# A change to a kernel

A Trainium2 kernel in Tile. Each change is traced through the code before it is run; then its result is given, and at the end why.

## The inputs

From the reference program:

~~~python
D_MODEL = 1024
BATCH = 1
SEQ = 1024
DEPTH = 2
N_A = DEPTH // 2
N_B = DEPTH - N_A
MEM_LEN = 256
MEM_HEADS = 4
MEM_DH = D_MODEL // (2 * MEM_HEADS)
MEM_WIDTH = MEM_HEADS * MEM_DH
GLA_HEADS = 4
GLA_DV = D_MODEL // (2 * GLA_HEADS)
GLA_DK = GLA_DV // 2
GLA_QK = GLA_HEADS * GLA_DK
GLA_V = GLA_HEADS * GLA_DV
GLA_RANK = 16
GLA_TAU = 16.0
GLA_CHUNK = 64
NSA_HEADS = 8
NSA_GROUPS = 2
NSA_HPG = NSA_HEADS // NSA_GROUPS
NSA_DH = D_MODEL // (2 * NSA_HEADS)
NSA_WIDTH = NSA_HEADS * NSA_DH
KV_WIDTH = NSA_GROUPS * NSA_DH
CMP_BLOCK = 32
CMP_STRIDE = 16
CMP_HIDDEN = 256
SEL_BLOCK = 64
SEL_TOPN = 16
WINDOW = 512
Q_BLOCK = 128
FFN_DIM = ((8 * D_MODEL // 3 + 127) // 128) * 128
CONV_WIDTH = 3
EPS = 1e-6
A_PROJ = 2 * GLA_QK + 2 * GLA_V + GLA_RANK + MEM_WIDTH
B_PROJ = NSA_WIDTH + 3 * NSA_HEADS + MEM_WIDTH
SHARED_KV_PROJ = 6 * KV_WIDTH
kernel_name = 'yoco_gla_nsa_hybrid'
F32 = jnp.float32
~~~

The reference program's inputs, by name, type and shape:

~~~text
x: float32 [1, 1024, 1024]
mem: float32 [1, 256, 1024]
g_mix: float32 [2, 1024]
g_ffn: float32 [2, 1024]
g_mem: float32 [2, 1024]
w_mem_kv: float32 [2, 1024, 1024]
w_up: float32 [2, 1024, 5632]
conv_w: float32 [2, 3, 2816]
conv_b: float32 [2, 2816]
w_down: float32 [2, 2816, 1024]
a_w_in: float32 [1, 1024, 2064]
a_w_alpha: float32 [1, 16, 256]
a_b_alpha: float32 [1, 256]
a_g_head: float32 [1, 128]
a_w_out: float32 [1, 1024, 1024]
g_kv: float32 [1024]
w_kv: float32 [1024, 768]
pe_k: float32 [32, 64]
pe_v: float32 [32, 64]
w_ck1: float32 [2048, 256]
w_ck2: float32 [256, 64]
w_cv1: float32 [2048, 256]
w_cv2: float32 [256, 64]
b_w_in: float32 [1, 1024, 1048]
b_w_out: float32 [1, 1024, 1024]
g_final: float32 [1024]
~~~

## The kernel

This version passes the check below. Parts that the changes do not touch are left out, as marked.

~~~python
from contextlib import ExitStack
import concourse.bass as bass
import concourse.tile as tile
from concourse import mybir
from concourse._compat import with_exitstack
F32 = mybir.dt.float32
F32R = mybir.dt.float32r
U8 = mybir.dt.uint8
AF = mybir.ActivationFunctionType
ALU = mybir.AluOpType
AX = mybir.AxisListType
P = 128
# ... lines 13 to 19 left out
LEVELS = (64, 32, 16, 8, 4, 2, 1)
# ... lines 21 to 27 left out
def kernel_body(
# ... lines 29 to 39 left out
    a_w: bass.AP,
    a_wv: bass.AP,
    a_walr: bass.AP,
    w_alpha: bass.AP,
    a_wo: bass.AP,
    kv_w: bass.AP,
    kv_v: bass.AP,
    pe: bass.AP,
    w_c1: bass.AP,
    w_c2: bass.AP,
    b_w: bass.AP,
    b_wo: bass.AP,
    out: bass.AP,
):
    nc = tc.nc
    cp = ctx.enter_context(tc.tile_pool(name="cp", bufs=1))
    wp = ctx.enter_context(tc.tile_pool(name="wp", bufs=1))
    sp = ctx.enter_context(tc.tile_pool(name="sp", bufs=4))
    pp = ctx.enter_context(tc.tile_pool(name="pp", bufs=8, space=bass.MemoryType.PSUM))
    dp = ctx.enter_context(tc.tile_pool(name="dp", bufs=1, space=bass.MemoryType.DRAM))
    count = [0]
    def nm(s):
        count[0] += 1
        return f"{s}_{count[0]}"
    def U(dt=F32, s="u"):
        return wp.tile([P, HT], dt, tag="u", name=nm(s), bufs=14)
    def V(dt=F32, s="v"):
        return wp.tile([P, 2 * HT], dt, tag="v", name=nm(s), bufs=32)
    def PS(s="ps"):
        return pp.tile([P, HT], F32, tag="ps", name=nm(s))
    def S(shape, dt=F32, s="s", bufs=4):
        return sp.tile(list(shape), dt, tag=s, name=nm(s), bufs=bufs)
    def f(t):
        return t.bitcast(F32)
    def hs(half):
        return slice(half * HT, (half + 1) * HT)
    def blend(*gens):
        live = [[0.0, total, g] for g, total in gens]
        while live:
            it = min(live, key=lambda e: e[0] / e[1])
            try:
                y = next(it[2])
            except StopIteration:
                live.remove(it)
                continue
            it[0] += y
            yield y
    def weave(*gens):
        drain(blend(*gens))
    def later(t, g):
        yield t
        yield from g
    def drain(g):
        for _ in g:
            pass
    def take(g, n):
        for _, y in zip(range(n), g):
            yield y
    mm = nc.tensor.matmul
    cs = cp.tile([P, C_ALL], F32, name="cs")
    idu = cp.tile([P, 2 * P], F32, name="idu")
    ident = idu[:, K_ID : K_ID + P]
    umat = idu[:, K_U : K_U + P]
    ones = U(s="ones")
    nc.vector.memset(ones[:, :P], 1.0 / D)
    nc.vector.memset(ones[:, P : 2 * P], 1.0 / P)
    on_dr, on_hr = (cp.tile([P, P], F32R, name=s) for s in ("on_dr", "on_hr"))
    for t, c in ((on_dr, 0), (on_hr, P)):
        nc.gpsimd.tensor_copy(t, ones[:, c : c + P])
    on_d = f(on_dr)
    epsc = cp.tile([P, 1], F32, name="epsc")
    nc.vector.memset(epsc, EPS)
    onec = cp.tile([P, 1], F32, name="onec")
    nc.vector.memset(onec, 1.0)
    LN_EXP = "natural_log_exp_and_others"
    nc.scalar.preload_act_table_set(LN_EXP)
    def follow(n, after, reason):
        tc.add_manual_dep(
            n.ins,
            after.ins.name,
            mybir.DependencyInfo(mybir.DependencyClass.NoSync, mybir.DependencyReason.DATA),
# ... lines 121 to 127 stand in the diff
    def col(c):
        return cs[:, c : c + 1]
    def wrl(s, n=1024):
        return wp.tile([P, n], F32R, tag="wrl", name=nm(s), bufs=6)
    def wraw(src, n=1024, s="w", gain=None):
        raw = wp.tile([P, n], F32, tag="raw", name=nm(s), bufs=4)
        nc.sync.dma_start(raw, src)
        if gain is not None:
            scaled(raw, *gain)
        return raw
    def scaled(raw, c, k, eng=None):
        rv = raw.rearrange("p (k c) -> p k c", k=k)
        g = cs[:, c : c + k].unsqueeze(2).broadcast_to(list(rv.shape))
        (eng or nc.vector).tensor_tensor(rv, rv, g, ALU.mult)
    def wload(src, n=1024, s="w", gain=None):
        return wsplit(wraw(src, n, s, gain), n, s)
    def wsplit(raw, n=1024, s="w"):
        wr, wl = wrl(s + "r", n), wrl(s + "l", n)
        split_act[0] = nc.scalar.activation(wr, raw, AF.Copy)
        split_low[0] = nc.vector.tensor_tensor(wl, raw, f(wr), ALU.subtract)
        return wr, wl
    split_act = [None]
    split_low = [None]
    down_act = [None]
    def kc(t):
        return t.rearrange("p (k c) -> p k c", k=KT)
    def wtile(src, s="w", gain=None, eng=None):
        wr, wl = wload(src, n=src.shape[-1], s=s, gain=None if gain is None else (gain, KT, eng))
        return tuple(t.rearrange("p (k c) -> p k c", c=P) for t in (wr, wl))
    def projg(ps, w, h):
        wr, wl = w
        n = len(h)
        for k in range(n):
            hr, hl = h[k]
            mm(ps, wr[:, k, :], hr, start=(k == 0), stop=False)
            mm(ps, wr[:, k, :], hl, start=False, stop=False)
            mm(ps, wl[:, k, :], hr, start=False, stop=(k == n - 1))
            if k % 2 == 1:
                yield 1.3
    def proj(ps, w, h):
        drain(projg(ps, w, h))
    def ahead_of(makers):
        nxt = makers[0]()
        for make in makers[1:] + [lambda: None]:
            now, nxt = nxt, make()
            yield now
    def packed(src, n, s, gain=None, eng=None):
        raw = S([P, 256], s="praw", bufs=1)[:, : KT * n]
        (eng or nc.gpsimd).dma_start(raw, src)
        if gain is not None:
            scaled(raw, gain, KT)
        w = wrl(s)
        nc.gpsimd.memset(f(w), 0.0)
        rv = raw.rearrange("p (k c) -> p k c", k=KT)
        wv = kc(w)
        nc.scalar.activation(wv[:, :, 0:n], rv, AF.Copy)
        nc.vector.tensor_tensor(wv[:, :, 32 : 32 + n], rv, f(w).rearrange("p (k c) -> p k c", k=KT)[:, :, 0:n], ALU.subtract)
        return wv
    def packed_proj(ps, w, h):
        for k in range(KT):
            hr, hl = h[k]
            mm(ps, w[:, k, :], hr, start=(k == 0), stop=False)
            mm(ps, w[:, k, :], hl, start=False, stop=(k == KT - 1))
    def rl_into(r, l, src, scale=None, chain=None):
        if scale is None:
            a = nc.scalar.activation(r, src, AF.Copy)
            b = nc.vector.tensor_tensor(l, src, f(r), ALU.subtract)
        else:
            a = nc.scalar.activation(r, src, AF.Copy, scale=scale)
            b = nc.vector.scalar_tensor_tensor(l, src, scale, f(r), ALU.mult, ALU.subtract)
        if chain is not None:
            for n, op in enumerate((a, b)):
                if chain[n] is not None:
                    follow(op, chain[n], "order")
                chain[n] = op
        return a
    def rl(src, scale=None, s="rl"):
        t = V(F32R, s)
        r, l = t[:, :HT], t[:, HT:]
        rl_into(r, l, src, scale)
        return r, l
    root = [None]
    def inv_rms(ms, n, y=None, a=None):
        y = U(s="rs") if y is None else y
        a = U(s="rt") if a is None else a
# ... lines 213 to 215 left out
        nc.vector.scalar_tensor_tensor(a[:, :n], ms, EPS, a[:, :n], ALU.add, ALU.mult)
        nc.vector.tensor_scalar(a[:, :n], a[:, :n], -0.5, 1.5, ALU.mult, ALU.add)
        nc.vector.tensor_tensor(y[:, :n], y[:, :n], a[:, :n], ALU.mult)
        return y
    class Norm:
# ... lines 221 to 225 left out
        def square(self, xt, s):
            t = U(s=s)[:, : self.w]
            a = nc.scalar.activation(t, xt, AF.Square)
            if self.past is not None:
                follow(a, self.past, "order")
            return t
        def add(self, xt):
            j = self.n % 2
            self.n += 1
            if self.acc[j] is None:
# ... lines 236 to 267 left out
    def gained(get, rs, gc, h, odd=(1, 3, 5, 7)):
        for k in range(KT):
            hf = U(s="hf")
            eng = nc.gpsimd if k in odd else nc.vector
            eng.tensor_tensor(hf, get(k), rs, ALU.mult)
            h.append(rl(hf, None if gc is None else col(gc + k), s="h"))
            yield 1.0
    def normed(norm, get, gc, h):
        yield from gained(get, norm.done(), gc, h)
    def reload(src, half, eng=None):
        def get(k):
            t = U(s="xre")
            (eng or nc.sync).dma_start(t, src[k, :, hs(half)])
            return t
        return get
    class MemKV:
        def __init__(self, l):
            self.l = l
        def load(self, eng):
            self.w0 = wraw(w_mk[self.l, 0], s="wmk")
            if self.l == 0:
                self.xm = [U(s="mem") for _ in range(4)]
            else:
                two = [V(s="mem") for _ in range(2)]
# ... lines 292 to 297 left out
        def prepare(self):
            M = 256
            for j in range(4):
                t = V(F32R, "mh")
                for i in range(2):
                    c = col(C_MEM + 8 * self.l + 2 * j + i)
                    r, lo = t[:, i * M : (i + 1) * M], t[:, HT + i * M : HT + (i + 1) * M]
                    rl_into(r, lo, self.xm[j][:, i * M : (i + 1) * M], c)
# ... lines 306 to 326 left out
        def project(self):
# ... lines 328 to 331 left out
            for j in range(2):
                ps = PS("mk")
                pk.append(ps)
                for i in range(2):
                    w = tuple(kc(t) for t in wsplit(self.w0, s="wmk")) if i + j == 0 else wtile(w_mk[l, 2 * j + i], "wmk")
# ... lines 337 to 343 left out
            for j in range(2):
                t = U(s="mkf")
                nc.vector.tensor_tensor(
                    t.rearrange("p (i m) -> p i m", i=2), pk[j].rearrange("p (i m) -> p i m", i=2), rsb, ALU.mult
                )
                self.K.append(rl(t, s="mK"))
            pv = [PS("mv") for _ in range(2)]
            for k2 in range(4):
                wr, wl = wload(w_mv[l, k2], s="wmv")
                for i in range(2):
                    k = 2 * k2 + i
# ... lines 355 to 373 left out
    class MemHead:
        def __init__(self, mkv, hd, half):
            self.mkv, self.hd, self.half = mkv, hd, half
        def query(self, w, h, rs):
# ... lines 378 to 380 left out
            nc.vector.scalar_tensor_tensor(t, pq, -(P**-0.5), rs, ALU.mult, ALU.mult)
# ... lines 382 to 384 left out
            rl_into(*self.q, t, None, ends)
            query_low.append(ends[1])
        def scores(self):
# ... lines 388 to 418 left out
            for t in range(4):
                sl = slice(t * M, (t + 1) * M)
                nc.vector.tensor_scalar(pt[:, sl], pt[:, sl], rc[:, t : t + 1], None, ALU.mult)
# ... lines 422 to 444 left out
    class Attend:
        def __init__(self, n):
            self.heads = []
            order = [("scores", 0), ("scores", 1)]
            for i in range(n):
                order.append(("turn", i))
                if i + 2 < n:
                    order += [("scores", i + 2), ("value", i)]
            self.order = order + [("value", i) for i in range(n - 2, n)]
        def step(self):
            if self.order and self.order[0][1] < len(self.heads):
                what, i = self.order.pop(0)
                getattr(self.heads[i], what)()
        def rest(self):
            while self.order:
                self.step()
                yield 1.2
    def mem_query(mkv, jobs, att, rs, gain=None):
        tiles = ahead_of([lambda wsrc=wsrc: wtile(wsrc, "wmq", gain) for _, wsrc, _ in jobs])
        for (hd, _, hh), w in zip(jobs, tiles):
# ... lines 465 to 468 left out
    def beside(dense, att, first, every):
        for n, y in enumerate(dense):
            yield y
            if n >= first and (n - first) % every == 0 and att.order:
# ... lines 473 to 475 left out
    def om_prep(half, om, have=()):
        get = reload(om_d, half)
        for k in range(KT):
            om.append(rl(have[k] if k < len(have) else get(k), s="om"))
            yield 1.0
    def out_proj(wsrc, half, xsrc, norm, om):
        def weight(m):
            w = wtile(wsrc[m], "wo")
            if wsrc is a_wo and half == 0 and m == 1:
                follow(split_low[0], query_low[6], "order")
            return w
        for m, w in enumerate(ahead_of([lambda m=m: weight(m) for m in range(KT)])):
            if xs[m] is None:
# ... lines 489 to 491 left out
            ps = PS("op")
            yield from projg(ps, w, om)
            nc.vector.tensor_tensor(xv, ps, xv, ALU.add)
            norm.add(xv)
            nc.scalar.dma_start(x_r[m, :, hs(half)], xv)
    def second_half(op, wsrc, xsrc, nn, gc):
        om = []
        def prep():
            yield 6.0
            yield from om_prep(1, om)
        weave((op, 5.2 * KT), (prep(), 10.0 + 6.0))
        B = {}
        weave(
            (out_proj(wsrc, 1, xsrc, nn[1], om), 41.0),
            (blocks0(nn[0], gc, B), 20.0),
        )
        return B, blocks1(nn[1], gc, B)
    def scaled_x(half, rs, gc, ks_):
        for k in ks_:
            xv = xs[k][:, hs(half)]
            nc.vector.scalar_tensor_tensor(xv, xv, col(gc + k), rs, ALU.mult, ALU.mult)
    def blocks0(norm, gc, B):
        yield 4.0
        rs = norm.done(True)
        yield 1.0
        for r, ks_ in ((1, (0, 1, 2, 3)), (2, (4, 5, 6, 7))):
            B[r] = []
            for k in ks_:
                scaled_x(0, rs, gc, (k,))
                B[r].append(rl(xs[k][:, hs(0)], s="B"))
                yield 2.0
    def blocks1(norm, gc, B):
        rs = norm.done()
        yield "norm"
        lo, hi = xs[:4], xs[4:]
        a, b = hs(0), hs(1)
        tt = nc.vector.tensor_tensor
        for r in (7, 6, 5, 4, 3):
            B[r] = []
        for j in range(4):
            scaled_x(1, rs, gc, (j, 4 + j))
            nc.sync.dma_start(h_d[j], hi[j][:, b])
            tt(lo[j][:, b], hi[j][:, b], lo[j][:, b], ALU.subtract)
            tt(lo[j][:, a], lo[j][:, b], lo[j][:, a], ALU.add)
            B[6].append(rl(lo[j][:, a], s="B"))
        for j in range(4):
            B[7].append(rl(lo[j][:, b], s="B"))
        past = yield "67"
        for j in range(4):
            for op in (
                tt(lo[j][:, b], hi[j][:, b], lo[j][:, a], ALU.subtract),
                tt(hi[j][:, a], hi[j][:, a], lo[j][:, a], ALU.subtract),
            ):
                follow(op, past, "order")
            B[5].append(rl(lo[j][:, b], s="B"))
        yield "5"
        for j in range(4):
            B[4].append(rl(hi[j][:, a], s="B"))
        yield "4"
        for j in range(4):
            t = U(s="hre")
            nc.sync.dma_start(t, h_d[j])
            B[3].append(rl(t, s="B"))
        yield "3"
    wal = cp.tile([65, 256], F32, name="wal")
    umask = cp.tile([P, len(LEVELS), 64], U8, name="umask")
    ind = cp.tile([P, 2], F32, name="ind")
    nc.vector.memset(ind, 0.0)
    for p in range(2):
        nc.vector.memset(ind[p * 64 : p * 64 + 64, p : p + 1], 1.0)
    head_gain = cp.tile([P, 1], F32, name="head_gain")
    def mix_a():
        mkv = MemKV(0)
        state = [None]
        def stats(half, h=None):
            n = Norm()
            chain = [None, None]
            tvs = []
            if half == 0:
                cg = S([P, KT], s="cg", bufs=1)
# ... lines 572 to 586 stand in the diff
            for k2, tv in enumerate(tvs):
                for i in range(2):
                    if h is not None:
                        k = 2 * k2 + i
# ... lines 591 to 598 stand in the diff
                    n.past = split_act[0]
                for i in range(2):
                    n.add(tv[:, i, :])
                    yield 0.5
            yield 2.0
            rs[half] = n.done(half == 1)
            rst[half] = n.by_token()
            yield 1.0
        def second_x(h):
            get = reload(x, 1, nc.gpsimd)
            for k in range(KT):
                h.append(rl(get(k), col(C_MIX + k), s="h"))
                yield 1.0
        def qkv_a(half, h, eng=None):
            kt, qt = V(s="gk"), V(s="gq")
            def evac(ps, q, hp):
                t = (kt, qt)[q]
                src, sc = (a.rearrange("p (c t) -> p c t", c=4) for a in (ps, rs[half]))
                dst = t.rearrange("p (c h t) -> p c h t", c=4, h=2)[:, :, hp, :]
                nc.vector.scalar_tensor_tensor(dst, src, (1.0, 0.125)[q], sc, ALU.mult, ALU.mult)
            late = []
            if w0:
                ws = [tuple(kc(t) for t in w) for w in w0]
                pair = [PS("qk") for _ in range(2)]
                for steps in (((0, 0), (1, 0)), ((0, 1), (1, 1))) + tuple(((k, 0), (k, 1)) for k in range(2, KT)):
                    for k, m in steps:
                        hr, hl = h[k]
                        wr, wl = ws[m]
                        mm(pair[m], wr[:, k, :], hr, start=(k == 0), stop=False)
                        mm(pair[m], wr[:, k, :], hl, start=False, stop=False)
                        mm(pair[m], wl[:, k, :], hr, start=False, stop=(k == KT - 1))
                    yield 1.3
                late += [(pair[m], 0, m) for m in range(2)]
            for q in range(1 if w0 else 0, 2):
                for hp in range(2):
                    w = wtile(a_w[2 * (1 - q) + hp], "wqk")
                    ps = PS("qk")
                    yield from projg(ps, w, h)
                    late.append((ps, q, hp))
                    if len(late) > 1 and rs[half] is not None:
                        evac(*late.pop(0))
            while late:
                evac(*late.pop(0))
            wq = packed(a_walr, 16, "walr", eng=eng)
            pa = PS("alr")
            packed_proj(pa, wq, h)
            aT = U(s="aT")
            nc.vector.tensor_tensor(aT[0:64, :], pa[0:64, :], rs[half][0:64, :], ALU.mult)
            nc.gpsimd.memset(aT[64:65, :], 1.0)
            yield 3.5
            g = gla(half, kt, qt, vts[half], aT, srs[half])
            self_out.append(g)
            yield from blend((values(half, h), 21.0), (take(g, (0, 9)[half]), 6.0))
        def values(half, h):
            pv = [PS("gv") for _ in range(4)]
            for k2 in range(4):
                wr, wl = wload(a_wv[k2], s="wv")
                for i in range(2):
                    k = 2 * k2 + i
                    r = wr[:, hs(i)]
                    lo = wl[:, hs(i)]
                    for c in range(4):
                        hr, hl = h[k][0][:, c * P : (c + 1) * P], h[k][1][:, c * P : (c + 1) * P]
                        mm(pv[c], hr, r, start=(k == 0), stop=False)
                        mm(pv[c], hr, lo, start=False, stop=False)
                        mm(pv[c], hl, r, start=False, stop=(k == KT - 1))
                        for _ in range(2):
                            if between:
                                between.pop(0)()
                    if half == 1:
                        yield 2.6
                if half == 0:
                    yield 5.2
            for c2 in range(2):
                v = V(s="vt")
                for i in range(2):
                    c = 2 * c2 + i
                    nc.scalar.activation(v[:, hs(i)], pv[c], AF.Copy, scale=rst[half][:, c : c + 1])
                    vts[half].append(v[:, hs(i)])
        def gate_weight(half, r):
            w = wtile(a_w[4 + r], "wr")
            if half == 0 and r == 0:
                gate_low[0] = split_low[0]
                for op in third_level:
                    follow(op, gate_low[0], "order")
            return w
        def gate_gen(half, h, sr, w0=None):
            srv = [V(s="sr") for _ in range(2)]
            def weight(r):
                return w0 if r == 0 and w0 is not None else gate_weight(half, r)
            for r, w in enumerate(ahead_of([lambda r=r: weight(r) for r in range(4)])):
# ... lines 690 to 692 left out
                nc.vector.tensor_tensor(s, ps, rs[half], ALU.mult)
# ... lines 694 to 697 left out
        gate_low, third_level = [None], []
        between = []
        def blocks(t, n):
            return t.rearrange("p (k n) -> p k n", n=n)
        def gla(half, kt, qt, vt, aT, sr):
            if half == 0:
                nc.vector.tensor_scalar(head_gain, col(C_HEAD), -0.5, None, ALU.mult)
            A = [V(s="A") for _ in range(2)]
            qk = V(s="gqk")
            nc.vector.tensor_tensor(qk, kt, qt, ALU.mult)
            la = V(s="la")
            e = V(s="ge")
            pd = None
            def sums(o):
                mm(pd[:, 2 * o : 2 * o + 2], qk[:, o * P : (o + 1) * P], ind, start=True, stop=True)
            def diagonal():
                dd = S([P, 16], s="dd", bufs=2)
                nc.scalar.activation(dd, pd[:, 0:16], AF.Copy)
                for j in range(2):
                    nc.vector.tensor_tensor(
                        blocks(A[j], P),
                        ident.unsqueeze(1).broadcast_to([P, 8, P]),
                        dd[:, 8 * j : 8 * j + 8].unsqueeze(2).broadcast_to([P, 8, P]),
                        ALU.mult,
                    )
            for j in range(2):
                pz = PS("z")
                for c in range(2):
                    o = (2 * j + c) * P
                    mm(pz[:, c * 256 : (c + 1) * 256], aT[0:65, o : o + P], wal, start=True, stop=True)
                ej = e[:, hs(j)]
                nc.scalar.activation(ej, pz, AF.Abs)
                nc.scalar.activation(ej, ej, AF.Exp, scale=-1.0)
                nc.scalar.activation(ej, ej, AF.Ln, bias=onec)
                nc.vector.scalar_tensor_tensor(la[:, hs(j)], pz, 0.0, ej, ALU.min, ALU.subtract)
                if half == 1 and j == 1:
                    pd = PS("diag")
                    between.extend([lambda o=o: sums(o) for o in range(8)])
                yield (0.9, (0.05, 0.75)[j])[half]
            if half == 0:
                pd = PS("diag")
                for o in range(8):
                    sums(o)
                diagonal()
                yield 0.9
            else:
                while between:
                    yield 0.1
            b = V(s="b")
            for j in range(2):
                pb = PS("b")
                for i in range(4):
                    o = j * HT + i * P
                    mm(pb[:, i * P : (i + 1) * P], la[:, o : o + P], umat, start=True, stop=True)
                nc.scalar.activation(b[:, hs(j)], pb, AF.Copy)
                if half == 1 and j == 1:
                    diagonal()
                yield (0.9, (0.05, 0.75)[j])[half]
            def lev(L):
                d = V(s="dec")
                bv = b.rearrange("p (k u l) -> p k u l", u=2, l=L)
                dv = d.rearrange("p (k u l) -> p k u l", u=2, l=L)
                n = 2 * HT // (2 * L)
                end = bv[:, :, 0, L - 1 : L].broadcast_to([P, n, L])
                two = [
                    nc.vector.tensor_tensor(dv[:, :, 0, :], end, bv[:, :, 0, :], ALU.subtract),
                    nc.vector.tensor_tensor(dv[:, :, 1, :], bv[:, :, 1, :], end, ALU.subtract),
                ]
                if half == 0 and L == LEVELS[2]:
                    third_level.extend(two)
                    if gate_low[0] is not None:
                        for op in two:
                            follow(op, gate_low[0], "order")
                nc.scalar.activation(d, d, AF.Exp)
                z = V(s="z")
                nc.gpsimd.memset(z, 0.0)
                tv = kt.rearrange("p (k u l) -> p k u l", u=2, l=L)
                nc.vector.tensor_tensor(dv[:, :, 0, :], dv[:, :, 0, :], tv[:, :, 0, :], ALU.mult)
                for p in range(2):
                    pr = slice(p * 64, p * 64 + 64)
# ... lines 778 to 784 stand in the diff
            for n, L in enumerate(LEVELS):
                if n + 2 < len(LEVELS):
                    ready.append(lev(LEVELS[n + 2]))
                d, z = ready[n]
                pl = [PS("lev") for _ in range(2)]
                for j in range(2):
                    for i in range(4):
                        o = 4 * j + i
                        mm(
                            pl[j][:, i * P : (i + 1) * P],
                            d[:, o * P : (o + 1) * P],
                            z[:, o, :],
                            start=True,
                            stop=True,
                        )
                    late = A[j].rearrange("p (h k u l) -> p h k u l", h=8, u=2, l=L)[:, :, :, 1, :]
                    got = pl[j].rearrange("p (h k l) -> p h k l", h=8, l=L)
                    if L >= 32:
                        for k in range(64 // L):
                            rows = slice(2 * L * k, 2 * L * k + L)
                            nc.scalar.activation(late[rows, :, k, :], got[rows, :, k, :], AF.Copy)
                    else:
                        mask = umask[:, n].rearrange("p (k l) -> p k l", l=L)
                        nc.vector.copy_predicated(late, mask.unsqueeze(1).broadcast_to([P, 8, 64 // L, L]), got)
                    yield 0.9
            qe = V(s="qe")
            nc.scalar.activation(qe, b, AF.Exp)
            dl = S([P, 8], s="dl", bufs=2)
            nc.vector.tensor_copy(dl, blocks(qe, P)[:, :, P - 1])
            nc.vector.tensor_tensor(qe, qe, qt, ALU.mult)
            kd = V(s="kd")
            end = blocks(b, P)[:, :, P - 1 : P].broadcast_to([P, 8, P])
            nc.vector.tensor_tensor(blocks(kd, P), end, blocks(b, P), ALU.subtract)
            nc.scalar.activation(kd, kd, AF.Exp)
            nc.vector.tensor_tensor(kd, kd, kt, ALU.mult)
            kT = V(s="kT")
            for j in range(2):
                pk = PS("kdT")
                for i in range(4):
                    o = j * HT + i * P
                    nc.tensor.transpose(pk[:, i * P : (i + 1) * P], kd[:, o : o + P], ident)
                nc.scalar.activation(kT[:, hs(j)], pk, AF.Copy)
                yield 0.5
            for j in range(2):
                po = [PS("go") for _ in range(2)]
                for c2 in range(2):
                    c = 2 * j + c2
                    last = half == 1 and c == 3
                    first = state[0] is None
                    v = vt[c]
                    if not last:
                        pst = PS("st")
                        for hp in range(2):
                            o = c * 256 + hp * P
                            mm(
                                pst[:, hp * 256 : (hp + 1) * 256],
                                kT[:, o : o + P],
                                v[:, hp * 256 : (hp + 1) * 256],
                                start=True,
                                stop=True,
                            )
                        new = S([P, 3 * P], s="state", bufs=2)[:, : 2 * P].rearrange("p (a b) -> p a b", a=2)
                        for hp in range(2):
                            for p in range(2):
                                pr = slice(p * 64, p * 64 + 64)
                                add = pst[pr, hp * 256 + p * P : hp * 256 + (p + 1) * P]
                                if first:
                                    nc.vector.tensor_copy(new[pr, hp, :], add)
                                else:
                                    nc.vector.scalar_tensor_tensor(
                                        new[pr, hp, :],
                                        state[0][pr, hp, :],
                                        dl[pr, 2 * c + hp : 2 * c + hp + 1],
                                        add,
                                        ALU.mult,
                                        ALU.add,
                                    )
                    def decayed(hp, begin):
                        for p in range(2):
                            o = c * 256 + hp * P
# ... lines 865 to 890 left out
                ob = [U(s="gob") for _ in range(2)]
                for p in range(2):
                    nc.scalar.activation(ob[p], po[p], AF.Copy)
                sqs = [U(s="gsq") for _ in range(2)]
                parts = []
                for p in range(2):
                    nc.scalar.activation(sqs[p], ob[p], AF.Square)
                    parts.append(rl(sqs[p], s="gsp"))
                yield 0.9
                for p in range(2):
                    sq = sqs[p]
                    ms = PS("gms")
                    for k, part in enumerate(parts[p]):
# ... lines 904 to 909 left out
                    nc.vector.scalar_tensor_tensor(sq, ms, EPS, sq, ALU.add, ALU.mult)
                    nc.vector.scalar_tensor_tensor(a, sq, 3.0, a, ALU.subtract, ALU.mult)
                    nc.vector.scalar_tensor_tensor(a, ob[p], head_gain, a, ALU.mult, ALU.mult)
                    for hp in range(2):
# ... lines 914 to 916 left out
                        nc.vector.tensor_tensor(av, av, sv, ALU.mult)
# ... lines 918 to 926 left out
        w0 = []
# ... lines 928 to 932 left out
        for to, src in ((cs, cst), (idu, kst[:, : 2 * P]), (wal, w_alpha), (mf[:, :448], msk)):
            nc.sync.dma_start(to, src)
        nc.gpsimd.tensor_copy(umask, mf[:, :448].rearrange("p (l u) -> p l u", u=64))
        w0.clear()
# ... lines 937 to 941 left out
        for half in range(2):
            def fill():
                jobs = [(hd, a_w[8 + hd], [(half, h[half])]) for hd in range(4)]
# ... lines 945 to 970 left out
    def ffn(l, blocks_, after):
# ... lines 972 to 974 left out
        nn = [Norm(w) for _, w in ends]
        silu = [None]
        ring = {}
        def slot(what, n, make):
            if what not in ring:
                ring[what] = [make() for _ in range(n)]
# ... lines 981 to 984 left out
        def either(n):
            if "A" not in ring:
                ring["A"] = [(V(F32R, "Ah"), V(F32R, "Al")) for _ in range(2)]
            return ring["A"][n]
        def raws():
            return [wp.tile([P, 1024], F32, tag="raw", name=nm("wu"), bufs=4) for _ in range(2)]
        class Up:
# ... lines 992 to 995 left out
            def load(self, k=None):
                if k is None:
                    self.load(0)
                    k = 1
                if k == 0:
                    self.raw = slot("raw", 2, raws)
# ... lines 1002 to 1004 left out
            def split(self, keys, src, hi, lo, past=None):
                a = nc.scalar.activation(hi, src, AF.Copy)
                b = nc.vector.tensor_tensor(lo, src, f(hi), ALU.subtract)
                if past is not None:
                    follow(a, past[0], "order")
                    follow(b, past[1], "order")
# ... lines 1011 to 1034 left out
            def product(self, ps, r, first, stop, behind=None):
                hi, lo = self.A[r]
                for j in range(4):
# ... lines 1038 to 1040 left out
                    if j == 0 and behind is not None:
                        follow(m, behind, "order")
# ... lines 1043 to 1093 left out
            def p4(self):
# ... lines 1095 to 1101 left out
                self.ended = nc.vector.tensor_tensor(self.c[0], self.c[0], self.t, ALU.mult)
                self.stored = self.store("B11" if self.mate is None else "B21", self.c[0])
# ... lines 1104 to 1106 left out
            def taps(self, src, edge, past=None):
# ... lines 1108 to 1110 left out
                for tap, sh in ((1, 1), (0, 2)):
                    op = nc.vector.scalar_tensor_tensor(
                        c[:, sh:], src[:, : HT - sh], col(cw + tap), c[:, sh:], ALU.mult, ALU.add
                    )
                    if past is not None:
                        follow(op, past, "order")
                    if edge is not None:
                        nc.vector.scalar_tensor_tensor(
                            c[:, :sh], edge[:, 2 - sh :], col(cw + tap), c[:, :sh], ALU.mult, ALU.add
# ... lines 1120 to 1125 left out
            def act0(self):
                self.act(0)
                self.acted = silu[0]
                follow(self.acted, root[0], "table")
            def act(self, half):
                silu[0] = nc.scalar.activation(self.c[half], self.c[half], AF.Silu)
            def end(self):
                self.c.append(self.taps(self.q, self.edge))
                self.act(1)
                nc.vector.tensor_tensor(self.c[1], self.c[1], self.up, ALU.mult)
            def mixed(self):
                def tt(past, *a):
                    op = nc.vector.tensor_tensor(*a)
                    if past is not None:
                        follow(op, past, "order")
                if self.mate is None:
# ... lines 1142 to 1172 left out
        def ahead(then, after):
            if after is not None:
                after.load(1)
            if then is not None and then.early:
                then.again()
        def run(u, last, then, after):
            nxt = [then] if then is not None else []
            u.p6()
            if after is not None:
# ... lines 1182 to 1212 left out
            if then is not None and then.s1 is None and not then.early:
# ... lines 1214 to 1217 left out
        order = []
        for i in range(2, PRE):
            order += [us[PRE + i - 2], us[i]]
        order += us[2 * PRE - 2 :] + [None]
        pair = us[:2]
        seq = pair + order[:-1]
# ... lines 1224 to 1246 left out
        then = order[0]
        each(order[:2], "load")
# ... lines 1249 to 1256 left out
        for u, then, after_ in zip(order, order[1:], order[2:] + [None]):
# ... lines 1258 to 1270 left out
        def fetch(i, to, src):
            d = nc.sync.dma_start(to, src)
            follow(d, prior[0] if i != 2 else us[-1].stored, "order")
# ... lines 1274 to 1288 left out
        def operand(i):
# ... lines 1290 to 1294 left out
            made = None
# ... lines 1296 to 1306 left out
            if r == 6:
                made = s2_()
            elif r == 7 and not soon:
                made = s3_()
            elif r == 5 and not soon:
                made = s1_again()
# ... lines 1313 to 1320 left out
            src = {4: a22, 6: a22, 2: a12, 3: a12}.get(r)
            if src is None:
                src = a21 if r == 7 else a11
            for t, ring_, k in ((src, a_ring, na), (raw_ring[i % AHEAD], b_ring, nb)):
# ... lines 1325 to 1327 left out
                made = made or b
                out_.append(w)
            if prior[1] is not None:
                follow(made, prior[1], "order")
# ... lines 1332 to 1341 left out
        def fetch_x(half, ks_):
            for k in ks_:
                if xs[k] is None:
# ... lines 1345 to 1381 left out
        def product(i, ps, ms, c=slice(0, HT), stop=False):
# ... lines 1383 to 1394 left out
        def down():
# ... lines 1396 to 1409 left out
            for i, (p, n) in enumerate(steps):
# ... lines 1411 to 1418 left out
                if n == 0 and r not in (2, 3):
                    ps[which] = [PS("dn") for _ in range(4)]
# ... lines 1421 to 1440 left out
            for t0, w in segs_:
                c = slice(t0, t0 + w)
# ... lines 1443 to 1481 left out
    def mix_b(second, h, rs, rst):
# ... lines 1483 to 1490 left out
        ckt = [[V(s="ck") for _ in range(2)] for _ in range(2)]
# ... lines 1492 to 1494 left out
        def comp_in(kind, half, ps):
            t = U(s="kcs")
            nc.vector.tensor_tensor(t, ps, rs[half], ALU.mult)
            pv = t.rearrange("p (m j) -> p j m", j=16)
            for jh in range(2):
                ck = ckt[kind][jh].rearrange("p (j g n) -> p j g n", j=8, g=2)
                js = slice(8 * jh, 8 * jh + 8)
                m0 = 1 - half
                for g in range(2):
                    gr = slice(g * 64, g * 64 + 64)
# ... lines 1505 to 1511 left out
        for kind in range(2):
            wkc.append(wtile(kv_w[kind], "wkc", G_KV, nc.gpsimd))
            follow(split_act[0], down_act[0], "order")
# ... lines 1515 to 1527 left out
        hid = [S([P, 3 * P], s="state", bufs=2)[:, : 2 * P].rearrange("p (a b) -> p a b", a=2) for _ in range(2)]
        rows = [slice(0, 64), slice(64, 128)]
        kr = [[V(F32R, "kr") for _ in range(2)] for _ in range(2)]
        kl = [[V(F32R, "kl") for _ in range(2)] for _ in range(2)]
        def keys(kind):
            def evac(half, pk):
                ps = U(s="ksf")
                nc.vector.tensor_tensor(ps, pk, rs[half], ALU.mult)
# ... lines 1536 to 1546 left out
        def compress():
            for kind in range(2):
                ph = [PS("hid") for _ in range(2)]
# ... lines 1550 to 1564 left out
        def mem_all():
# ... lines 1566 to 1568 left out
            while len(att.order) > 3:
# ... lines 1570 to 1573 left out
        cw = [S([P, 2 * W], F32R, s="state", bufs=2).rearrange("p (j w) -> p j w", j=2) for _ in range(2)]
# ... lines 1575 to 1600 left out
        q2 = [[None, None] for _ in range(4)]
        late_split = []
        def queries(m):
            def evac(half, pq):
                ps = U(s="qf")
                nc.vector.tensor_tensor(ps, pq, rs[half], ALU.mult)
                t = q2[m][half] = V(F32R, "q2")
                def split(g):
# ... lines 1609 to 1611 left out
                    nc.vector.scalar_tensor_tensor(t[b, hs(g)], ps[a, :], sc, f(t)[a, hs(g)], ALU.mult, ALU.subtract)
# ... lines 1613 to 1623 left out
        def values(half, cs_):
            pv = [PS("nv") for _ in cs_]
            NG = 256 + 24
            for k2 in range(4):
                raw = wraw(kv_v[k2], 2 * NG, "wnv")
                eng = nc.gpsimd if half else nc.vector
                rv = raw[:, : 2 * NG].rearrange("p (i c) -> p i c", i=2)
                for c0, c1, gain in ((0, 256, G_KV), (256, NG, G_B)):
                    part = rv[:, :, c0:c1]
                    g = cs[:, gain + 2 * k2 : gain + 2 * k2 + 2].unsqueeze(2).broadcast_to([P, 2, c1 - c0])
                    eng.tensor_tensor(part, part, g, ALU.mult)
                wr, wl = wsplit(raw[:, : 2 * NG], 2 * NG, "wnv")
                for i in range(2):
                    k = 2 * k2 + i
# ... lines 1638 to 1646 left out
            for ps, c in zip(pv, cs_):
                if val[half] is None:
# ... lines 1649 to 1651 left out
                nc.vector.tensor_scalar(ope[:, 4 * half + c, :], ps[:, 256:NG], tok, -87.0, ALU.mult, ALU.max)
# ... lines 1653 to 1668 left out
        class Unit:
# ... lines 1670 to 1678 left out
            def first(self, before=None):
# ... lines 1680 to 1689 left out
                for i in range(2):
# ... lines 1691 to 1703 left out
                    for br, (t, n, banks) in enumerate(((ss, qt + 1, [[w * P] for w in split_keys(qt + 1)]), (sw, nw, near))):
# ... lines 1705 to 1711 left out
                        for pi, bank in enumerate(banks):
# ... lines 1713 to 1732 left out
                            if nbank >= 2:
                                step = next(owed, None)
                                if nbank == 2 and step is not None:
                                    follow(step, met, "order")
# ... lines 1737 to 1744 left out
            def factors(self):
# ... lines 1746 to 1750 left out
                met = nc.vector.scalar_tensor_tensor(rcf, smf, 1e-30, ope[:, qt, 6 * u : 6 * u + 6], ALU.max, ALU.mult)
                nc.vector.reciprocal(rcf, rcf)
                yield met
                for i in range(2):
                    ss, sw = self.sc[i]
                    comp = self.sc[0][1][:, self.oc + 64 * i : self.oc + 64 * i + ncmp]
                    for br, src in ((1, ss[:, : (qt + 1) * P]), (2, sw[:, : nw * P]), (0, comp)):
                        if br == 0 or (br == 2 and i == 1 and qt >= 4):
                            nc.gpsimd.tensor_scalar(src, src, rc[:, i, br : br + 1], None, ALU.mult)
                        elif br == 2 and i == 0:
                            nc.scalar.activation(src, src, AF.Copy, scale=rc[:, i, br : br + 1])
                        else:
                            nc.vector.tensor_scalar(src, src, rc[:, i, br : br + 1], None, ALU.mult)
# ... lines 1764 to 1785 left out
            def third(self):
# ... lines 1787 to 1790 left out
                for n, (pf, c, br, k) in enumerate(items):
                    for i in range(2):
# ... lines 1793 to 1805 left out
                        if n < 2:
                            follow(m, self.turned, "order")
# ... lines 1808 to 1821 left out
        for i in range(n + 2):
# ... lines 1823 to 1844 left out
            if i == n - 1:
                get = reload(om_d, 0)
                ready = [get(k) for k in range(4)]
# ... lines 1848 to 1853 left out
    def finish(seg, rs):
        t0, w = seg
        for k in range(KT):
# ... lines 1857 to 1859 left out
            nc.vector.scalar_tensor_tensor(o[:, k % 2], xv, col(C_FIN + k), rs, ALU.mult, ALU.mult)
# ... lines 1861 to 1869 left out
    def closed(o, k0, seg, rs, parts=(0, 2), past=None):
        for k in parts:
            part = o[:, k : k + 2]
            m = nc.vector.tensor_tensor(part, part, rs.unsqueeze(1).broadcast_to(list(part.shape)), ALU.mult)
            if past is not None:
                follow(m, past, "order")
# ... lines 1876 to 1898 left out
def _layout(a):
# ... lines 1900 to 1906 left out
    def cols(v):
# ... lines 1908 to 1913 left out
    cst[:, C_MIX : C_MIX + 16] = cols(a["g_mix"])
    cst[:, C_FFN : C_FFN + 16] = cols(a["g_ffn"])
    cst[:, C_MEM : C_MEM + 16] = cols(a["g_mem"])
    cst[:, C_KV : C_KV + 8] = cols(a["g_kv"])
    cst[:, C_FIN : C_FIN + 8] = cols(a["g_final"])
    cst[:, C_HEAD] = a["a_g_head"][0]
    cst[:, C_CW:C_CB] = a["conv_w"].reshape(2, 3, NF, P).transpose(3, 0, 2, 1).reshape(P, -1)
    cst[:, C_CB:C_ALL] = cols(a["conv_b"])
# ... lines 1922 to 1933 left out
    msk = np.zeros((P, len(LEVELS), 64), f32)
    u = np.arange(64)[None, :]
    for n, L in enumerate(LEVELS):
        msk[:, n] = (q // (2 * L) == u // L) & (q % (2 * L) < L)
# ... lines 1938 to 1943 left out
    i["a_w"] = mt(np.concatenate([w[:, 0:512], w[:, 1024:1536], w[:, 1552:2064]], axis=1))
# ... lines 1945 to 1989 left out
~~~

## The check

Each version is built for the chip and then run in the instruction-level simulator with its race detector on. The run must end, and the outputs must be finite and agree with the reference within bounds. A version can fail by a data race, a semaphore race, a deadlock, NaN or inf, wrong values, a read of memory that it has not written, or a refusal by the build. The simulator fills memory that was never written with NaN and refuses most reads of bytes that still belong to an earlier tile. Tile gives a tile its slot at its first write; tiles of one tag take their slots in the order in which the code first writes them, while other ready work may be reordered; a deadlock over slots is found when the kernel is built.

## Change 1, to the kernel above

~~~diff
--- before.py
+++ after.py
@@ -121,7 +121,7 @@
             reason=reason,
         )
     warm = PS("warm")
-    for _ in range(13):
+    for _ in range(11):
         mm(warm[:, :P], ones[:, :P], ones[:, :P], start=True, stop=True)
     def back_to_exp(after):
         follow(nc.scalar.preload_act_table_set(LN_EXP), after, "table")
@@ -572,15 +572,16 @@
                 nc.scalar.dma_start(cg, cst[:, C_MIX : C_MIX + KT])
                 raws = [wp.tile([P, 1024], F32, tag="raw", name=nm("wqk"), bufs=4) for _ in range(2)]
                 w0.extend((wrl("wqkr"), wrl("wqkl")) for _ in range(2))
-                parts = {0: [(0, 0)], 1: [(1, 0)], 3: [(0, 1)], 4: [(1, 1)]}
+                parts = {0: [(0, 0, 2)], 1: [(1, 0, 2)], 2: [(0, 2, 4)], 3: [(1, 2, 4)], 4: [(0, 4, 8)], 5: [(1, 4, 8)]}
             for k2 in range(4):
                 t = V(s="x0")
                 tv = t.rearrange("p (k t) -> p k t", k=2)
                 if half == 0:
                     for i in range(2):
                         nc.sync.dma_start(tv[:, i, :], x[2 * k2 + i, :, hs(half)])
-                        for m, j in parts.get(2 * k2 + i, []):
-                            nc.sync.dma_start(raws[m][:, hs(j)], a_w[2 + m, :, hs(j)])
+                        for m, c0, c1 in parts.get(2 * k2 + i + (k2 > 1), []):
+                            cols = slice(c0 * P, c1 * P)
+                            nc.sync.dma_start(raws[m][:, cols], a_w[2 + m, :, cols])
                 else:
                     nc.gpsimd.dma_start(tv, x[2 * k2 : 2 * k2 + 2, :, hs(half)].rearrange("k p t -> p k t"))
                 tvs.append(tv)
@@ -591,8 +592,9 @@
                         t = V(F32R, "h")
                         h.append((t[:, :HT], t[:, HT:]))
                         n.past = rl_into(*h[-1], tv[:, i, :], cg[:, k : k + 1], chain)
-                        for m, j in parts.get(k, []):
-                            rl_into(w0[m][0][:, hs(j)], w0[m][1][:, hs(j)], raws[m][:, hs(j)], None, chain)
+                        for m, c0, c1 in parts.get(k + (k > 3), []):
+                            cols = slice(c0 * P, c1 * P)
+                            rl_into(w0[m][0][:, cols], w0[m][1][:, cols], raws[m][:, cols], None, chain)
                         yield 1.0
             for k2, tv in enumerate(tvs):
                 if half == 0:
@@ -778,7 +780,11 @@
                     zv = z[pr].rearrange("p (o q k l) -> p o q k l", q=2, k=64 // L, l=L)[:, :, p]
                     d5 = d[pr].rearrange("p (o k u l) -> p o k u l", o=8, u=2, l=L)[:, :, :, 1, :]
                     q5 = qt[pr].rearrange("p (o k u l) -> p o k u l", o=8, u=2, l=L)[:, :, :, 1, :]
-                    (nc.gpsimd if p > half else nc.vector).tensor_tensor(zv, d5, q5, ALU.mult)
+                    made = (nc.gpsimd if p > half else nc.vector).tensor_tensor(zv, d5, q5, ALU.mult)
+                    if half == 0 and p == 0 and L == LEVELS[1]:
+                        third_level.append(made)
+                        if gate_low[0] is not None:
+                            follow(made, gate_low[0], "order")
                 return d, z.rearrange("p (o q) -> p o q", o=8)
             ready = [lev(LEVELS[0]), lev(LEVELS[1])]
             yield (0.9, 0.3)[half]
~~~

### Trace

1. The hunks in order.
 a. `for _ in range(11)`: two fewer warm-up matmuls into the `warm` PSUM tile, all on `ones`.
 b. `parts` in `stats`: the map goes from {0, 1, 3, 4} with half-width pieces `(m, j)` to {0, 1, 2, 3, 4, 5} with `(m, c0, c1)` in units of 128 columns.
 c. The load loop: the key becomes `2 * k2 + i + (k2 > 1)`; the DMA goes into `raws[m][:, cols]` (tag "raw", bufs 4) from `a_w[2 + m, :, cols]`.
 d. The split loop: the key becomes `k + (k > 3)`; `rl_into` writes `w0[m][0][:, cols]` and `w0[m][1][:, cols]` (tag "wrl", bufs 6).
 e. `lev`: the product into `zv` is kept as `made`. For half 0, p 0, L = 32 it goes into `third_level`, and if `gate_low[0]` is set it gets a NoSync edge.

2. Warm-up. Each matmul has `start=True, stop=True` on `warm[:, :P]`, so each overwrites the last and no accumulation depends on the number. The operands `ones[:, :P]` are written by `nc.vector.memset(ones[:, :P], 1.0 / D)`. Eleven or thirteen leaves the same bytes. Closed.

3. Legality of the new slices. `cols = slice(c0 * P, c1 * P)` gives 0:256, 256:512 and 512:1024. All lie within the 1024 columns of `raws[m]` and of `wrl`, and start on 4-byte elements. The copy is an ACTIVATE and the subtract a VectorE op with SBUF operands, all from partition 0. The local name `cols` shadows nothing that `stats` uses in the printed lines; the function `cols(v)` belongs to `_layout`. No growth in space.

4. Which pieces are loaded? Run the load loop for half 0:
 - k2 = 0: i = 0 gives key 0, piece (0, 0, 2), m 0 columns 0:256. i = 1 gives key 1, piece (1, 0, 2), m 1 columns 0:256.
 - k2 = 1: `(k2 > 1)` is False. i = 0 gives key 2, (0, 2, 4), m 0 columns 256:512. i = 1 gives key 3, (1, 2, 4), m 1 columns 256:512.
 - k2 = 2: `(k2 > 1)` is True. i = 0 gives 4 + 0 + 1 = 5, (1, 4, 8), m 1 columns 512:1024. i = 1 gives 6, absent, so `[]`.
 - k2 = 3: keys 7 and 8, absent.
 Key 4 is never formed: the largest key for k2 = 1 is 3 and the smallest for k2 = 2 is 5. The entry `4: [(0, 4, 8)]` is therefore never used. m 0 gets 512 of its 1024 columns, m 1 gets all 1024.

5. Does the split loop catch key 4 instead? Its key is `k + (k > 3)` with `k = 2 * k2 + i`: k = 0, 1, 2, 3 give 0, 1, 2, 3, and k = 4, 5, 6, 7 give 5, 6, 7, 8. Key 4 is skipped here too. The two loops agree, so no piece is split before it is loaded, but `w0[0][0][:, 512:1024]` and `w0[0][1][:, 512:1024]` get no `rl_into`. In the old code keys 0, 1, 3, 4 with j = 0, 1 covered both halves of both weights, so the old loops filled all columns.

6. Are those columns read? In `qkv_a`, `if w0:` takes `ws = [tuple(kc(t) for t in w) for w in w0]`, and `kc` views a tile as 8 blocks of 128. Then `steps` runs (0,0), (1,0), then (0,1), (1,1), then (k,0), (k,1) for k = 2 to 7. For m = 0 the trips k = 0 to 3 read columns 0:512, all written. The trip k = 4, m = 0 does `mm(pair[0], wr[:, 4, :], hr, start=False, stop=False)` with `wr` being `ws[0][0]`, and reads columns 512:640. Trips 5, 6 and 7 read 640:1024. `wl` is read in the same blocks.

7. Could another line write those bytes under that name? `raws` and `parts` are local to `stats`, and the w0 tiles come from `w0.extend((wrl("wqkr"), wrl("wqkl")) for _ in range(2))` there. Printed uses of `w0` in `mix_a` are this extend, the split, `w0.clear()` after the constants are loaded, and the read in `qkv_a`. Lines 928 to 932 and 937 to 941 are left out. `raws` is out of their reach, and the old code, complete in itself, gave them no need to fill any part of w0. The `memset` in `packed` is on its own tile. On the printed lines the second half of `w0[0]` has no writer.

8. What do the bytes hold? The tile has its slot from its first write, at columns 0:256. The remaining columns are either SBUF never written (NaN in the simulator) or the leftovers of an earlier "wrl" tile, whose read is refused. The w0 tiles are made early in the first layer, and the printed setup before them writes no "wrl" tile, so fresh memory is the likelier case. Either way the matmul at k = 4 reads memory that this version has not written. If the run were let past it, NaN would enter `pair[0]` and then `kt` through `evac`. That is a consequence of the same read.

9. The edge in `lev`. For half 0, p 0, `p > half` is 0 > 0, False, so `made` is on VectorE. `gate_low[0]` is `split_low[0]`, a VectorE subtract as well. Does the edge close a cycle? The gate split waits for its raw weight and "wrl" slots, freed by projection and value matmuls. For half 0 `take(g, 0)` draws nothing from `gla` beside the values, so the matmuls of `values` do not wait on `z`. The split's printed operands include nothing from `lev`. L = 16 already has the same kind of edge, and L = 32 lies earlier in the chain, so its only new consumers are the level matmuls. Whether the weight's slots wait on such a consumer would turn on the left-out lines 937 to 970; no printed line makes them do so. This NoSync edge only orders two instructions of one queue; the true dependences on `d` and `z` stay with Tile. For `z`, the `memset` on gpsimd precedes and Tile tracks it. No fault follows here.

10. The chain order. `rl_into(..., None, chain)` links ACT to ACT and DVE to DVE in trace order. With the pieces at keys 0, 1, 2, 3 and 5, each split follows the h split of the same k, and its DMA was issued in the earlier loop. There is no backward edge, so it closes.

11. Weighing. The skipped key 4 is certain on every schedule: it is Python-time arithmetic, and it leaves half of the first key weight unloaded and unsplit. It is met at the fifth k-block of the first projection. The forecast is a read of memory never written, with NaN as the neighbouring reading if the simulator reports only the value.

Verdict before the run: it reads memory that it has not written, or goes out of bounds (chance of passing: 2 in 100).

### Result

The version read memory that it had not written, or went out of bounds.

~~~text
RuntimeError: Attempt to read data for sbuf tensor wqkr_6_112 (id: 20) accessed memory that's uninitialized
~~~

## Trying a fix

Steps 4 to 7 already found this: key 4 is never formed in either loop, so `4: [(0, 4, 8)]` is unused. `wqkr_6_112` is the high tile of a `wqkr` pair from `w0.extend`, in agreement with the unwritten columns 512:1024 of `w0[0][0]`. Keys 5 and 6 match both loops.

~~~diff
--- before.py
+++ after.py
@@ -573,5 +573,5 @@
                 raws = [wp.tile([P, 1024], F32, tag="raw", name=nm("wqk"), bufs=4) for _ in range(2)]
                 w0.extend((wrl("wqkr"), wrl("wqkl")) for _ in range(2))
-                parts = {0: [(0, 0, 2)], 1: [(1, 0, 2)], 2: [(0, 2, 4)], 3: [(1, 2, 4)], 4: [(0, 4, 8)], 5: [(1, 4, 8)]}
+                parts = {0: [(0, 0, 2)], 1: [(1, 0, 2)], 2: [(0, 2, 4)], 3: [(1, 2, 4)], 5: [(0, 4, 8)], 6: [(1, 4, 8)]}
             for k2 in range(4):
                 t = V(s="x0")
~~~

At k = 4 and 5 both loops now form keys 5 and 6, so all six pieces are loaded and split and both weights cover columns 0:1024. No tile is added, and each split follows its load. The second piece of weight 1 moves from k = 4 to k = 5. What remains is the `lev` edge for L = 32, whose order against left-out lines could hide a deadlock; the existing L = 16 edge makes that unlikely. Chance of passing: 87 in 100.

The patched version passed the check.

The run confirms that all six pieces are now loaded and split before their readers, and that the `lev` edge for L = 32 brings no deadlock here; the patched version was not run on a chip. The piece of weight 1 that moves from k = 4 to k = 5 is its third, `(1, 4, 8)`, not its second as written before the run. The patch cures the fault and keeps every part of the change. It gives up no part and adds no edge. The 11 warm-up matmuls and the edge were never run alone, so neither is proven by itself.

## Why change 1 failed

The rule comes from the check: a matmul's read of bytes that nothing wrote is refused. It is applied per byte, so a tile whose first columns are written is not safe to read whole. Before the change both loops used the plain index, and the keys 0, 1, 3 and 4 were all formed, so both halves of both weights were loaded and split.

On a chip the matmuls would take whatever the slot held for half of a key weight, so the key values would be wrong (not run); the code settles that harm.

The trace in hindsight. The forecast was right, by the right cause. Step 4 decided it by listing the keys, step 5 showed the split loop skips the same one, and step 6 found the reader. The result settles step 8's open choice: "uninitialized" means fresh memory, not an earlier tile's leftovers. Step 7 leaned on left-out lines 928 to 932 and 937 to 941 and partly on an inference about the old code; the message bears it out. Step 9 left the slot question for the new `lev` edge open over lines 937 to 970. The patched version keeps that edge, as well as the 11 warm-up matmuls, and passes, so neither fails the check there.

To carry over. When a change re-keys a lookup with a default such as `parts.get(key, [])` and offsets the key by a condition, list every key the loop forms, match them against the dictionary's entries, and add up the columns written per tile against those the consumer reads.
